# Transformer layer: dilated attention, retention, memory cross-attention, gated feed-forward

A Trainium2 kernel in Tile, and a series of changes to it. Each change is traced through the code, then its result is given.

The kernel runs one hybrid layer for 512 tokens on one core, with most matrix products done as three float32r matmuls over high and low halves made by `split`. Weights stream through `load` and `take` into pairs of `u` tiles, and activations, scores and transposed blocks share the same twenty slots of `up`. TensorE fills eight `ps` banks, ScalarE and VectorE evacuate them, GpSimd does SBUF elementwise work, and small `work` and `small` tiles carry intermediates. Python lists such as `fill` and the function `weave` fix the code order in which projections, retention heads, attention heads and memory steps are issued. All waits are generated from tile accesses, and a slot is freed once the last access to its tile is done.

## The inputs

The reference program's inputs, by name, type and shape:

~~~text
x: float32 [1, 512, 1024]
mem: float32 [1, 256, 1024]
pre_mix_g: float32 [1, 1024]
post_mix_g: float32 [1, 1024]
w_in: float32 [1, 1024, 3584]
attn_gn_g: float32 [1, 512]
ret_gn_g: float32 [1, 512]
w_out: float32 [1, 1024, 1024]
pre_mem_g: float32 [1, 1024]
post_mem_g: float32 [1, 1024]
mem_norm_g: float32 [1, 1024]
w_q_mem: float32 [1, 1024, 1024]
w_kv_mem: float32 [1, 1024, 2048]
w_o_mem: float32 [1, 1024, 1024]
pre_ffn_g: float32 [1, 1024]
post_ffn_g: float32 [1, 1024]
w_gate_up: float32 [1, 1024, 5632]
w_down: float32 [1, 2816, 1024]
~~~

## The kernel

This version passes the check below.

~~~python
import math
from contextlib import ExitStack
import numpy as np
import concourse.bass as bass
import concourse.tile as tile
from concourse import mybir
from concourse.masks import make_identity
from concourse._compat import with_exitstack
F32 = mybir.dt.float32
F32R = mybir.dt.float32r
BF16 = mybir.dt.bfloat16
I32 = mybir.dt.int32
AF = mybir.ActivationFunctionType
ALU = mybir.AluOpType
AX = mybir.AxisListType
P = 128
D = 1024
S = 512
NM = 256
KT = D // P
TB = S // P
AH, AD = 8, 64
RH, RD = 4, 128
ROT = 16
XH, XD = 4, 256
FF = 2816
FT = FF // P
EPS = 1e-6
GN_EPS = 1e-5
PATTERNS = ((128, 1), (512, 4), (2048, 16))
NEG = -1.0e30
@with_exitstack
def hybrid_layer(ctx, tc, t, out):
    nc = tc.nc
    cp = ctx.enter_context(tc.tile_pool(name="cp", bufs=1))
    up = ctx.enter_context(tc.tile_pool(name="up", bufs=20))
    rawp = ctx.enter_context(tc.tile_pool(name="rawp", bufs=2))
    wk = ctx.enter_context(tc.tile_pool(name="wk", bufs=4))
    sm = ctx.enter_context(tc.tile_pool(name="sm", bufs=4))
    psp = ctx.enter_context(tc.tile_pool(name="psp", bufs=8, space=bass.MemoryType.PSUM))
    cnt = [0]
    def uname(p):
        cnt[0] += 1
        return f"{p}{cnt[0]}"
    def bank(name):
        return psp.tile([P, 512], F32, tag="ps", name=uname(name))
    def unit(name, dt=F32):
        return up.tile([P, 2048], dt, tag="u", name=uname(name))
    def pair(name):
        return unit(name + "h", F32R), unit(name + "l", F32R)
    def work(name):
        return wk.tile([P, 512], F32, tag="w2k", name=uname(name))
    def row(name):
        return wk.tile([P, D], F32, tag="w4k", name=uname(name), bufs=2)
    def junk():
        return wk.tile([P, D], BF16, tag="junk", name=uname("junk"), bufs=1)
    def small(shape, name):
        big = math.prod(shape[1:]) > 8
        return sm.tile(shape, F32, tag="big" if big else "tiny", name=uname(name), bufs=2 if big else 32)
    def cut(pr, *idx):
        return pr[0][idx], pr[1][idx]
    def part(pr, c0, n):
        return pr[0][:, c0:c0 + n], pr[1][:, c0:c0 + n]
    def mm3(o, sta, mov, start, stop):
        (sh, sl), (mh, ml) = sta, mov
        nc.tensor.matmul(o, lhsT=sh, rhs=mh, start=start, stop=False)
        nc.tensor.matmul(o, lhsT=sh, rhs=ml, start=False, stop=False)
        nc.tensor.matmul(o, lhsT=sl, rhs=mh, start=False, stop=stop)
    def split(src, hi, lo, scale=None):
        if scale is None:
            nc.scalar.copy(hi, src)
            nc.vector.tensor_sub(lo, src, hi.bitcast(F32))
        else:
            nc.scalar.mul(hi, src, scale)
            nc.vector.scalar_tensor_tensor(lo, src, scale, hi.bitcast(F32), op0=ALU.mult, op1=ALU.subtract)
    chunks = [(name, i) for name, idx in (
        ("w_in", range(14)), ("w_kv", range(8)), ("w_out", (2, 3, 0, 1)), ("w_q", range(4)), ("w_o", range(4)),
        ("w_gu", range(FT)), ("w_dn", range(FT // 2))) for i in idx]
    loaded = {}
    def load(pieces=1):
        key = chunks.pop(0)
        src = t[key[0]][key[1]]
        raw = rawp.tile([P, 2048], F32, tag="raw", name=uname("raw"))
        w = pair("w")
        n = 2048 // pieces
        for i in range(pieces):
            c = slice(i * n, (i + 1) * n)
            nc.sync.dma_start(raw[:, c], src[:, c])
        n = 2048 // max(2, pieces)
        for i in range(max(2, pieces)):
            c = slice(i * n, (i + 1) * n)
            split(raw[:, c], w[0][:, c], w[1][:, c])
        loaded[key] = w
    def take(name, i, ahead=2):
        while (name, i) not in loaded:
            load()
        while chunks and len(loaded) - 1 < ahead:
            load()
        return loaded.pop((name, i))
    def ahead(name, i):
        while (name, i) in chunks:
            load()
    def rsqrt(v, n, name):
        y = small([P, n], name + "y")
        w = small([P, n], name + "w")
        if n == 1:
            nv = small([P, 1], name + "n")
            nc.vector.tensor_scalar(y.bitcast(I32), v.bitcast(I32), -0.5, 1597463007.0, op0=ALU.mult, op1=ALU.add)
            nc.vector.tensor_scalar_mul(nv, v, -0.5)
            for _ in range(3):
                nc.vector.tensor_scalar(w, y, y, nv, op0=ALU.mult, op1=ALU.mult)
                nc.vector.tensor_scalar(y, w, 1.5, y, op0=ALU.add, op1=ALU.mult)
            return y
        nc.vector.tensor_scalar(y.bitcast(I32), v.bitcast(I32), -0.5, 1597463007.0, op0=ALU.mult, op1=ALU.add)
        for _ in range(3):
            nc.vector.tensor_mul(w, y, y)
            nc.vector.scalar_tensor_tensor(w, w, -0.5, v, op0=ALU.mult, op1=ALU.mult)
            nc.vector.scalar_tensor_tensor(y, w, 1.5, y, op0=ALU.add, op1=ALU.mult)
        return y
    def row_rstd(rows, n, width, name, eps=EPS):
        ss = small([P, n], name + "s")
        for i, r in enumerate(rows):
            nc.scalar.activation(junk()[:, :width], r, AF.Square, accum_out=ss[:, i:i + 1])
        v = small([P, n], name + "v")
        nc.vector.tensor_scalar(v, ss, 1.0 / width, eps, op0=ALU.mult, op1=ALU.add)
        return rsqrt(v, n, name)
    def load_rows(name):
        x = [unit("x") for _ in range(2)]
        for i in range(2):
            nc.sync.dma_start(x[i].rearrange("p (b d) -> p b d", b=2),
                              t["x"][i * 256:(i + 1) * 256, :].rearrange("(b p) d -> p b d", p=P))
        return [x[b // 2][:, (b % 2) * D:(b % 2 + 1) * D] for b in range(TB)]
    def load_gain(name):
        g = wk.tile([P, D], F32, tag="g", name=uname("g"), bufs=2)
        src = t[name]
        nc.sync.dma_start(g, bass.AP(tensor=src.tensor, offset=src.offset, ap=[[0, P], [1, D]]))
        return g
    def bcast_row(col, n, dst):
        ps = bank("bc")
        for b in range(n):
            dg = wk.tile([P, P], F32, tag="diag", name=uname("diag"), bufs=1)
            nc.vector.tensor_scalar_mul(dg, ident, col[:, b:b + 1])
            nc.tensor.matmul(ps[:, b * P:(b + 1) * P], lhsT=ones, rhs=dg, start=True, stop=True)
        nc.vector.tensor_copy(dst, ps[:, :n * P])
    gT = cp.tile([P, 3, KT], F32, name="gT")
    nc.sync.dma_start(gT, t["gT"])
    hT = [pair("hT") for _ in range(2)]
    def hx(k, c0, n):
        return part(hT[k // 4], (k % 4) * S + c0, n)
    def load_xT(k):
        raw = work("xraw")
        nc.sync.dma_start(raw, t["xT"][:, k, :])
        split(raw, *hx(k, 0, S), gT[:, 0, k:k + 1])
    ident = cp.tile([P, P], F32, name="ident")
    ones = cp.tile([P, P], F32, name="ones")
    nc.gpsimd.memset(ones, 1.0)
    make_identity(nc, ident)
    load_xT(0)
    load(4)
    load_xT(1)
    load_xT(2)
    load_xT(3)
    load(2)
    for k in range(4, KT):
        load_xT(k)
    load()
    x = load_rows("x")
    load()
    w_rqk = [take("w_in", i, 0) for i in range(4)]
    rope = unit("rope").rearrange("p (c s) -> p c s", c=4)
    nc.sync.dma_start(rope, t["rope"])
    warm = bank("warm")
    for _ in range(12):
        nc.tensor.matmul(warm[:, :P], lhsT=ones, rhs=ones, start=True, stop=True)
    rqT, rkT = unit("rqT"), unit("rkT")
    pss = [bank("rqk") for _ in range(8)]
    def rqk(f, k):
        w = w_rqk[k // 2]
        mm3(pss[f], part(w, (k % 2) * D + f * P, P), hx(k, 0, S), k == 0, k == KT - 1)
    for k in range(4):
        for f in range(8):
            rqk(f, k)
    rstd0 = row_rstd(x, TB, D, "r0")
    rbc = None
    for f in range(8):
        for k in range(4, KT):
            rqk(f, k)
        ps = pss[f]
        if rbc is None:
            sc = work("sc")
            nc.scalar.copy(sc, ps)
            ps = sc
            pss[0] = None
            rbc = work("rbc")
            bcast_row(rstd0, TB, rbc)
            for i in range(4):
                nc.gpsimd.tensor_mul(rope[:, i, :], rope[:, i, :], rbc)
        dst = (rqT if f % 2 == 0 else rkT)[:, (f // 2) * S:(f // 2 + 1) * S]
        t1, t2 = work("t1"), work("t2")
        nc.vector.tensor_mul(t1, ps, rope[:, 0, :])
        nc.vector.tensor_mul(t2[0:64], ps[64:128], rope[64:128, 1, :])
        nc.vector.tensor_mul(t2[64:128], ps[0:64], rope[0:64, 1, :])
        nc.gpsimd.tensor_add(dst, t1, t2)
    w_rqk.clear()
    def tok_proj(c0, name, evict):
        ws = []
        def one(b):
            if b == 0:
                ws[:] = [take("w_in", c0, 1), take("w_in", c0 + 1, 2)]
            ps = bank(name)
            for k in range(KT):
                mm3(ps, hx(k, b * P, P), part(ws[k // 4], (k % 4) * 512, 512), k == 0, k == KT - 1)
            if b == TB - 1:
                ws.clear()
            evict(b, ps)
        return [lambda b=b: one(b) for b in range(TB)]
    rv, rg = unit("rv"), unit("rg")
    def evict_rv(b, ps):
        nc.scalar.mul(rv[:, b * 512:(b + 1) * 512], ps, rstd0[:, b:b + 1])
    def evict_rg(b, ps):
        nc.scalar.activation(rg[:, b * 512:(b + 1) * 512], ps, AF.Silu, scale=rstd0[:, b:b + 1])
    for f in tok_proj(4, "rv", evict_rv):
        f()
    decay = unit("decay").rearrange("p (h s) -> p h s", h=RH)
    nc.sync.dma_start(decay, t["decay"])
    lmask = cp.tile([P, S], F32, name="lmask")
    nc.sync.dma_start(lmask, t["lmask"])
    for f in tok_proj(6, "rg", evict_rg):
        f()
    yT = {}
    def yx(k, c0, n):
        return part(yT[k // 4], (k % 4) * S + c0, n)
    def y_transposed(src, k):
        if k // 4 not in yT:
            yT[k // 4] = pair("yT")
        ps = bank("yt")
        for b in range(TB):
            c = b * 512 + (k % 4) * P
            nc.tensor.transpose(ps[:, b * P:(b + 1) * P], src[:, c:c + P], ident)
        split(ps, *yx(k, 0, S), gT[:, 2, k:k + 1])
    off = [0, 512, 1024, 896]
    inn = {}
    def ret_inner(h):
        u = unit("innT")
        inn[h] = []
        for m in range(TB):
            n = S - m * P
            ps = bank("inn")
            nc.tensor.matmul(ps[:, :n], lhsT=rkT[:, h * S + m * P:h * S + (m + 1) * P],
                             rhs=rqT[:, h * S + m * P:(h + 1) * S], start=True, stop=True)
            it = u[:, off[m]:off[m] + n]
            nc.vector.tensor_mul(it, ps[:, :n], decay[:, h, :n])
            inn[h].append(it)
    def ret_outer(h):
        ro = bank("ro")
        st = small([P, TB, 6], "rst")
        mv = small([P, TB, 2], "rmv")
        for b in range(TB):
            for m in range(b + 1):
                nc.tensor.matmul(ro[:, b * P:(b + 1) * P], lhsT=inn[h][m][:, (b - m) * P:(b - m + 1) * P],
                                 rhs=rv[:, m * 512 + h * RD:m * 512 + (h + 1) * RD],
                                 start=m == 0, stop=m == b)
        del inn[h]
        for b in range(TB):
            nc.vector.bn_stats(st[:, b, :], ro[:, b * P:(b + 1) * P])
        for b in range(TB):
            nc.vector.bn_aggr(mv[:, b, :], st[:, b, :])
        v = small([P, TB], "rvv")
        nc.vector.tensor_scalar(v, mv[:, :, 1], GN_EPS, None, op0=ALU.add)
        rs = rsqrt(v, TB, "rr")
        z = work("rz")
        for b in range(TB):
            nc.vector.tensor_scalar(z[:, b * P:(b + 1) * P], ro[:, b * P:(b + 1) * P], mv[:, b, 0:1], rs[:, b:b + 1],
                                    op0=ALU.subtract, op1=ALU.mult)
        rgh = rg.rearrange("p (b h d) -> p b h d", b=TB, h=RH)[:, :, h, :]
        nc.gpsimd.tensor_mul(rgh, z.rearrange("p (b d) -> p b d", b=TB), rgh)
    def ret_out(h):
        y_transposed(rg, 4 + h)
    qk = [unit("qk", F32R) for _ in range(4)]
    kl = unit("kl", F32R)
    av = unit("av")
    ha, hb = slice(0, 64), slice(64, 128)
    def split_q(f, v):
        for i, (h, g) in enumerate(((ha, hb), (hb, ha))):
            o = qk[f][:, i * S:(i + 1) * S]
            nc.scalar.copy(o[h], v[h])
            nc.vector.tensor_sub(o[g], v[h], o[h].bitcast(F32))
    def split_k(f, v):
        for i, (h, g) in enumerate(((ha, hb), (hb, ha))):
            o = qk[f][:, (2 + i) * S:(3 + i) * S]
            nc.scalar.copy(o[h], v[h])
            nc.vector.tensor_sub(kl[h, f * S:(f + 1) * S], v[h], o[h].bitcast(F32))
            nc.scalar.copy(o[g], o[h].bitcast(F32))
    hr = ROT // 2
    swap = [*range(hr, ROT), *range(hr), *range(ROT, 32)]
    def head_proj(c0, store, name):
        ws = {}
        def one(f):
            if f % 2 == 0:
                ws[0] = take("w_in", c0 + f // 2)
            w = ws[0]
            ps = bank(name)
            for k in range(KT):
                mm3(ps, part(w, k * 256 + (f % 2) * P, P), hx(k, 0, S), k == 0, k == KT - 1)
            t1, t2 = work("t1"), work("t2")
            nc.vector.tensor_mul(t1, ps, rope[:, 2, :])
            nc.vector.stream_shuffle(t2, ps, swap)
            nc.gpsimd.tensor_mul(t2, t2, rope[:, 3, :])
            nc.gpsimd.tensor_add(t1, t1, t2)
            store(f, t1)
        return [lambda f=f: one(f) for f in range(4)]
    def evict_av(b, ps):
        nc.scalar.mul(av[:, b * 512:(b + 1) * 512], ps, rstd0[:, b:b + 1])
    scale = AD ** -0.5
    poff = [512 + 384, 1024, 512, 0]
    sbank = [(2, 0), (2, 256), (1, 0), (0, 0)]
    pts, pTs, oTb, lsum = {}, {}, {}, {}
    ya = unit("ya")
    def att_scores(h):
        pr, hh = h // 2, h % 2
        rows = slice(hh * 64, hh * 64 + 64)
        if hh == 0:
            lsum[pr] = small([P, TB, 2], "al")
        l = lsum[pr]
        pt = unit("p")
        mx = small([P, TB], "amx")
        nm = small([P, TB], "anm")
        bk = [bank("s") for _ in range(3)]
        for qb in (3, 2, 0, 1):
            n = (qb + 1) * P
            nn = max(n, 256)
            c = qk[pr][:, hh * S + qb * P:hh * S + (qb + 1) * P]
            ps = bk[sbank[qb][0]][:, sbank[qb][1]:sbank[qb][1] + nn]
            nc.tensor.matmul(ps, lhsT=c, rhs=qk[pr][:, (2 + hh) * S:(2 + hh) * S + nn], start=True, stop=False)
            nc.tensor.matmul(ps, lhsT=c[rows], rhs=kl[rows, pr * S:pr * S + nn], start=False, stop=True)
            nc.vector.tensor_tensor_reduce(pt[:, poff[qb]:poff[qb] + n], ps[:, :n], lmask[:, S - n:S], scale,
                                           -3.0e38, ALU.add, ALU.max, mx[:, qb:qb + 1])
        nc.vector.tensor_scalar_mul(nm, mx, -1.0)
        for qb in (3, 2, 0, 1):
            c = slice(poff[qb], poff[qb] + (qb + 1) * P)
            nc.scalar.activation(pt[:, c], pt[:, c], AF.Exp, bias=nm[:, qb:qb + 1], scale=1.0,
                                 accum_out=l[:, qb, hh:hh + 1])
        pts[h] = pt
    def att_transposes(h):
        pt = pts.pop(h)
        u = unit("pT")
        bk = [bank("ptr") for _ in range(3)]
        for kb in (0, 1, 3, 2):
            ps = bk[off[kb] // 512]
            for qb in range(kb, TB):
                o = off[kb] % 512 + (qb - kb) * P
                nc.tensor.transpose(ps[:, o:o + P], pt[:, poff[qb] + kb * P:poff[qb] + (kb + 1) * P], ident)
        nc.scalar.copy(u[:, 0:512], bk[0])
        nc.vector.tensor_copy(u[:, 512:1024], bk[1])
        nc.scalar.copy(u[:, 1024:1280], bk[2][:, :256])
        pTs[h] = u
    def att_values(h):
        pr, hh = h // 2, h % 2
        rows = slice(hh * 64, hh * 64 + 64)
        if hh == 0:
            oTb[pr] = bank("oT")
        u = pTs.pop(h)
        for kb in range(TB):
            nc.tensor.matmul(oTb[pr][rows, kb * P:S], lhsT=av[:, kb * 512 + h * AD:kb * 512 + (h + 1) * AD],
                             rhs=u[:, off[kb]:off[kb] + S - kb * P], start=kb == 0, stop=kb == TB - 1)
        if hh == 1:
            ot = work("ot")
            nc.scalar.copy(ot, oTb.pop(pr))
            oTb[pr] = ot
    def att_norm(pr):
        ot = oTb.pop(pr)
        l = lsum.pop(pr)
        ps = bank("otr")
        for b in range(TB):
            nc.tensor.transpose(ps[:, b * P:(b + 1) * P], ot[:, b * P:(b + 1) * P], ident)
        sq = work("sq")
        nc.scalar.activation(sq, ps, AF.Square)
        ss = small([P, TB, 2], "ass")
        nc.vector.tensor_reduce(ss, sq.rearrange("p (b h d) -> p b h d", b=TB, h=2), axis=AX.X, op=ALU.add)
        l2 = small([P, TB, 2], "al2")
        nc.vector.tensor_mul(l2, l, l)
        nc.vector.tensor_scalar_mul(l2, l2, EPS)
        v = small([P, TB * 2], "avv")
        nc.vector.scalar_tensor_tensor(v.rearrange("p (b h) -> p b h", b=TB), ss, 1.0 / AD, l2,
                                       op0=ALU.mult, op1=ALU.add)
        rs = rsqrt(v, TB * 2, "ar").rearrange("p (b h) -> p b h", b=TB)
        y = ya.rearrange("p (b q h d) -> p b q h d", b=TB, q=4, h=2)[:, :, pr]
        nc.vector.tensor_tensor(y,
                                ps.rearrange("p (b h d) -> p b h d", b=TB, h=2),
                                rs[:, :, :, None].to_broadcast([P, TB, 2, AD]), op=ALU.mult)
    def att_out(pr):
        y_transposed(ya, pr)
    mem = {}
    def mem_prepare():
        raw = rawp.tile([P, KT, NM], F32, tag="raw", name=uname("memTr"))
        nc.sync.dma_start(raw, t["memT"])
        m = pair("memT")
        for k in range(KT):
            split(raw[:, k, :], *part(m, k * NM, NM), gT[:, 1, k:k + 1])
        mem["T"] = m
        mem["k"], mem["v"] = pair("kT"), pair("vm")
    def mem_stats():
        mrow = rawp.tile([P, 2, D], F32, tag="raw", name=uname("mrow"))
        nc.sync.dma_start(mrow, t["mem"].rearrange("(b p) d -> p b d", p=P))
        mem["r"] = row_rstd([mrow[:, b, :] for b in range(2)], 2, D, "rm")
        mem["bc"] = cp.tile([P, NM], F32, name="mbc")
        bcast_row(mem["r"], 2, mem["bc"])
    def mem_keys(f):
        if f % 2 == 0:
            mem["w"] = take("w_kv", f // 2, 1)
        ps = bank("mk")
        for k in range(KT):
            mm3(ps[:, :NM], part(mem["w"], k * 256 + (f % 2) * P, P), part(mem["T"], k * NM, NM), k == 0, k == KT - 1)
        kf = work("kf")
        nc.vector.tensor_mul(kf[:, :NM], ps[:, :NM], mem["bc"])
        hi, lo = part(mem["k"], f * NM, NM)
        nc.scalar.copy(hi, kf[:, :NM])
        nc.gpsimd.tensor_sub(lo, kf[:, :NM], hi.bitcast(F32))
    def mem_values(c, b):
        if b == 0:
            mem["w"] = [take("w_kv", 4 + 2 * c + i, i) for i in range(2)]
        ps = bank("mv")
        for k in range(KT):
            mm3(ps, part(mem["T"], k * NM + b * P, P), part(mem["w"][k // 4], (k % 4) * 512, 512), k == 0, k == KT - 1)
        vf = work("vf")
        nc.scalar.mul(vf, ps, mem["r"][:, b:b + 1])
        hi, lo = part(mem["v"], b * D + c * 512, 512)
        nc.scalar.copy(hi, vf)
        nc.gpsimd.tensor_sub(lo, vf, hi.bitcast(F32))
    def weave(main, fill, every):
        main, fill = list(main), list(fill)
        done = 0
        for i, m in enumerate(main):
            m()
            while fill and done < (i + 1) * every:
                fill.pop(0)()
                done += 1
        return fill
    def steps(n, stages):
        r = []
        for i in range(n + len(stages) - 1):
            for s, fn in enumerate(stages):
                if 0 <= i - s < n:
                    r.append(lambda fn=fn, j=i - s: fn(j))
        return r
    aq = head_proj(8, split_q, "aq")
    ak = head_proj(10, split_k, "ak")
    mem_stats()
    rest = weave(steps(RH, [ret_inner, ret_outer]), aq + ak, 0.75)
    avs = tok_proj(12, "av", evict_av)
    for f in rest:
        f()
    avs[0]()
    att_scores(0)
    avs[1]()
    avs[2]()
    att_scores(1)
    avs[3]()
    mem_prepare()
    fill = [lambda f=f: mem_keys(f) for f in range(8)] + [lambda c=c, b=b: mem_values(c, b) for c in range(2) for b in range(2)]
    def filler(n=1):
        for _ in range(n):
            if fill:
                fill.pop(0)()
    for i in range(AH):
        att_transposes(i)
        if i:
            filler()
        if i % 2 == 0 and i >= 2:
            att_norm(i // 2 - 1)
        if i + 2 < AH:
            att_scores(i + 2)
        if i % 3 == 2:
            filler()
        att_values(i)
    x = load_rows("x")
    g1 = load_gain("post_mix_g")
    ret_out(0)
    att_norm(3)
    ret_out(1)
    filler()
    ret_out(2)
    ret_out(3)
    for p in range(3):
        att_out(p)
    ahead("w_out", 2)
    filler(9)
    att_out(3)
    w_out = {c: take("w_out", c, 0) for c in (2, 3, 0, 1)}
    def residual(pss, b, g):
        ss = small([P, 2], "ps")
        z = row("z")
        v = small([P, 1], "pv")
        for n in range(2):
            c = slice(n * 512, (n + 1) * 512)
            nc.scalar.activation(junk()[:, :512], pss[n], AF.Square, accum_out=ss[:, n:n + 1])
            if n == 0:
                nc.vector.tensor_scalar(v, ss[:, 0:1], 1.0 / D, EPS, op0=ALU.mult, op1=ALU.add)
            else:
                nc.vector.tensor_scalar(v, ss[:, 1:2], 1.0 / D, v, op0=ALU.mult, op1=ALU.add)
            nc.vector.tensor_mul(z[:, c], pss[n], g[:, c])
        rs = rsqrt(v, 1, "pr")
        for n in range(2):
            c = slice(n * 512, (n + 1) * 512)
            nc.vector.scalar_tensor_tensor(x[b][:, c], z[:, c], rs, x[b][:, c], op0=ALU.mult, op1=ALU.add)
    def normed(b, g):
        rs = row_rstd([x[b]], 1, D, "nr")
        h = row("h")
        nc.vector.scalar_tensor_tensor(h, x[b], rs, g, op0=ALU.mult, op1=ALU.mult)
        return h
    def transposed(src, dst, nt, c0):
        for half in range(2):
            ps = bank("tp")
            for j in range(4):
                k = half * 4 + j
                nc.tensor.transpose(ps[:, j * P:(j + 1) * P], src[:, k * P:(k + 1) * P], ident)
            d = [a.rearrange("p (k s) -> p k s", s=nt)[:, half * 4:half * 4 + 4, c0:c0 + P] for a in dst(half)]
            split(ps.rearrange("p (k s) -> p k s", k=4), *d)
    order = (4, 5, 6, 7, 0, 1, 2, 3)
    def out_proj(bs, lhs, ws, ks, name, outer):
        pss = {b: [bank(name) for _ in range(2)] for b in bs}
        def one(b, n, i):
            k = ks[i]
            mm3(pss[b][n], lhs(k, b), part(ws[k // 2], (k % 2) * D + n * 512, 512), i == 0, i == KT - 1)
        for c in range(outer):
            for b in bs:
                for n in range(2):
                    for i in (2 * c, 2 * c + 1):
                        one(b, n, i)
        for b in bs:
            for n in range(2):
                for i in range(2 * outer, KT):
                    one(b, n, i)
        return pss
    def y_lhs(k, b):
        return yx(k, b * P, P)
    g2 = load_gain("pre_mem_g")
    HT = 2
    h2 = {}
    def mix_half(hf):
        bs = (2 * hf, 2 * hf + 1)
        pss = out_proj(bs, y_lhs, w_out, order, "o1", 2)
        hs = []
        for b in bs:
            residual(pss[b], b, g1)
            hs.append(normed(b, g2))
        return hs
    def to_half(hs, hf, store):
        p = pair("hh")
        for i, h in enumerate(hs):
            transposed(h, lambda half: p, 256, i * P)
        store[hf] = p
    hs0 = mix_half(0)
    hs1 = mix_half(1)
    w_out.clear()
    wq = [take("w_q", c, 0) for c in range(4)]
    to_half(hs0, 0, h2)
    qT, pT, oT = {}, {}, {}
    def query(hf, f):
        if f == 0:
            qT[hf] = pair("qT")
        ps = bank("q")
        for k in range(KT):
            mm3(ps[:, :256], part(wq[f // 2], k * 256 + (f % 2) * P, P), part(h2[hf], k * 256, 256), k == 0, k == KT - 1)
        split(ps[:, :256], *part(qT[hf], f * 256, 256))
    xs = XD ** -0.5
    pms = {}
    def x_scores(b):
        hf, c0 = b // 2, (b % 2) * P
        pm = row("pm")
        l = small([P, XH], "xl")
        mx = small([P, XH], "xm")
        nm = small([P, XH], "xn")
        rl = small([P, XH], "xr")
        kT = mem["k"]
        for hp in range(2):
            ps = bank("xs")
            for h in (2 * hp, 2 * hp + 1):
                for d in range(2):
                    f = 2 * h + d
                    mm3(ps[:, (h % 2) * NM:(h % 2 + 1) * NM], part(qT[hf], f * 256 + c0, P), part(kT, f * NM, NM),
                        d == 0, d == 1)
            c = slice(2 * hp, 2 * hp + 2)
            nc.vector.tensor_reduce(mx[:, c], ps.rearrange("p (h m) -> p h m", h=2), axis=AX.X, op=ALU.max)
            nc.vector.tensor_scalar_mul(nm[:, c], mx[:, c], -xs)
            for h in (2 * hp, 2 * hp + 1):
                nc.scalar.activation(pm[:, h * NM:(h + 1) * NM], ps[:, (h % 2) * NM:(h % 2 + 1) * NM], AF.Exp,
                                     bias=nm[:, h:h + 1], scale=xs, accum_out=l[:, h:h + 1])
            nc.vector.reciprocal(rl[:, c], l[:, c])
            for h in (2 * hp, 2 * hp + 1):
                m = slice(h * NM, (h + 1) * NM)
                nc.vector.tensor_scalar_mul(pm[:, m], pm[:, m], rl[:, h:h + 1])
        pms[b] = pm
    def x_transposes(b):
        hf = b // 2
        if b % 2 == 0:
            pT[hf] = pair("xpT")
        transposed(pms.pop(b), lambda half: pT[hf], 256, (b % 2) * P)
    def x_values(hf):
        oT[hf] = pair("oTx")
        v = mem["v"]
        for f in range(8):
            h = f // 2
            ps = bank("xo")
            for m in range(2):
                mm3(ps[:, :256], part(v, m * D + f * P, P), part(pT[hf], (2 * h + m) * 256, 256), m == 0, m == 1)
            split(ps[:, :256], *part(oT[hf], f * 256, 256))
        del pT[hf]
    def o_lhs(k, b):
        return part(oT[b // 2], k * 256 + (b % 2) * P, P)
    for f in range(8):
        query(0, f)
    to_half(hs1, 1, h2)
    for f in range(4):
        query(1, f)
    x_scores(0)
    query(1, 4)
    query(1, 5)
    x_scores(1)
    query(1, 6)
    query(1, 7)
    h2.clear()
    wo = [take("w_o", c, 0) for c in range(4)]
    g3 = load_gain("post_mem_g")
    x_transposes(0)
    x_scores(2)
    x_transposes(1)
    x_scores(3)
    x_values(0)
    x_transposes(2)
    nat = tuple(range(KT))
    g4 = load_gain("pre_ffn_g")
    h3 = [pair("h3") for _ in range(2)]
    def mem_block(b):
        residual(out_proj((b,), o_lhs, wo, nat, "o2", 0)[b], b, g3)
        return normed(b, g4)
    def h3_block(h, b):
        transposed(h, lambda half: [a.rearrange("p (k s) -> p k s", k=4) for a in h3[half]], S, b * P)
    def to_h3(h, b):
        for half in range(2):
            ps = bank("tp")
            for j in range(4):
                k = half * 4 + j
                nc.tensor.transpose(ps[:, j * P:(j + 1) * P], h[:, k * P:(k + 1) * P], ident)
            d = [a.rearrange("p (k s) -> p k s", k=4)[:, :, b * P:(b + 1) * P] for a in h3[half]]
            split(ps.rearrange("p (k s) -> p k s", k=4), *d)
    h = mem_block(0)
    x_transposes(3)
    x_values(1)
    ha = mem_block(1)
    to_h3(h, 0)
    hb = mem_block(2)
    to_h3(ha, 1)
    hc = mem_block(3)
    af = []
    def gx(k, c0, n):
        return part(h3[k // 4], (k % 4) * S + c0, n)
    def gate_up(w, pg, pu, c0, n):
        for j, ps in enumerate((pg, pu)):
            for k in range(KT):
                mm3(ps[:, c0:c0 + n], part(w, k * 256 + j * P, P), gx(k, c0, n), k == 0, k == KT - 1)
    def swish(f, pg, pu):
        sg = work("sg")
        nc.scalar.activation(sg, pg, AF.Silu)
        if f % 4 == 0:
            af.append(unit("af"))
        nc.vector.tensor_mul(af[-1][:, (f % 4) * S:(f % 4 + 1) * S], sg, pu)
    first = []
    for f in range(2):
        w, pg, pu = take("w_gu", f), bank("g"), bank("u")
        gate_up(w, pg, pu, 0, 256)
        if f == 0:
            to_h3(hb, 2)
        first.append((w, pg, pu))
    to_h3(hc, 3)
    for f, (w, pg, pu) in enumerate(first):
        gate_up(w, pg, pu, 256, 256)
        swish(f, pg, pu)
    first.clear()
    for f in range(2, FT):
        w, pg, pu = take("w_gu", f), bank("g"), bank("u")
        gate_up(w, pg, pu, 0, S)
        swish(f, pg, pu)
    g5 = load_gain("post_ffn_g")
    aT = {}
    def split_a(i):
        hi, lo = pair("a")
        for j in range(min(4, FT - 4 * i)):
            c = slice(j * S, (j + 1) * S)
            nc.scalar.copy(hi[:, c], af[i][:, c])
            nc.gpsimd.tensor_sub(lo[:, c], af[i][:, c], hi[:, c].bitcast(F32))
        aT[i] = hi, lo
    pss = [[bank("dn") for _ in range(2)] for _ in range(TB)]
    NL = 4
    def down(b, n, k, w):
        mm3(pss[b][n], part(aT[k // 4], (k % 4) * S + b * P, P), part(w, (k % 2) * D + n * 512, 512),
            k == 0, k == FT - 1)
    for c in range(FT // 2 - NL):
        if c % 2 == 0:
            split_a(c // 2)
        w = take("w_dn", c)
        for b in range(TB):
            for n in range(2):
                for k in (2 * c, 2 * c + 1):
                    down(b, n, k, w)
    for i in range(len(af)):
        if i not in aT:
            split_a(i)
    ws = [take("w_dn", c, 0) for c in range(FT // 2 - NL, FT // 2)]
    for b in range(TB):
        for n in range(2):
            for k in range(FT - 2 * NL, FT):
                down(b, n, k, ws[(k - (FT - 2 * NL)) // 2])
        residual(pss[b], b, g5)
        for n in range(2):
            c = slice(n * 512, (n + 1) * 512)
            nc.sync.dma_start(out[b * P:(b + 1) * P, c], x[b][:, c])
def _constants():
    f = np.float32
    pos = np.arange(S).astype(f)
    def table(dim, theta):
        inv = (f(theta) ** (-(np.arange(0, dim, 2).astype(f) / f(dim)))).astype(f)
        ang = pos[:, None] * inv[None, :]
        return np.cos(ang).astype(f), np.sin(ang).astype(f)
    rope = np.zeros((P, 4, S), f)
    cos, sin = table(RD, 10000.0)
    rope[:64, 0], rope[64:, 0] = cos.T, cos.T
    rope[:64, 1], rope[64:, 1] = sin.T, -sin.T
    cos, sin = table(ROT, 500000.0)
    rope[:, 2] = 1.0
    for r in (0, 64):
        rope[r:r + 8, 2], rope[r + 8:r + 16, 2] = cos.T, cos.T
        rope[r:r + 8, 3], rope[r + 8:r + 16, 3] = -sin.T, sin.T
    log_g = np.log(f(1.0) - f(2.0) ** (f(-5.0) - np.arange(RH, dtype=f))).astype(f)
    rel = np.arange(S, dtype=f)[None, :] - np.arange(P, dtype=f)[:, None]
    decay = np.where(rel[:, None, :] >= 0, np.exp(log_g[None, :, None] * np.maximum(rel, 0)[:, None, :]), 0)
    decay = decay * RD ** -0.5
    d = np.arange(P)[:, None] + (S - P) - np.arange(S)[None, :]
    cnt = sum(((d >= 0) & (d <= w) & (d % r == 0)).astype(np.int64) for w, r in PATTERNS)
    lmask = np.where(cnt > 0, np.log(np.maximum(cnt, 1)) / AD ** -0.5, NEG)
    return {"rope": rope, "decay": np.ascontiguousarray(decay, f), "lmask": np.ascontiguousarray(lmask, f)}
def _layout(inp):
    a = {k: np.asarray(v) for k, v in inp.items()}
    def cols(w, c0):
        return w[:, c0:c0 + 256].reshape(KT, P, 256).transpose(1, 0, 2).reshape(P, 2048)
    def tiles(w, ca, cb):
        return np.concatenate([w[:, ca:ca + P].reshape(KT, P, P), w[:, cb:cb + P].reshape(KT, P, P)], axis=2) \
            .transpose(1, 0, 2).reshape(P, 2048)
    def wide(w, c0, half):
        return w[half * 512:(half + 1) * 512, c0:c0 + 512].reshape(4, P, 512).transpose(1, 0, 2).reshape(P, 2048)
    def rows(w):
        n = w.shape[0] // 256
        return w.reshape(n, 2, P, w.shape[1]).transpose(0, 2, 1, 3).reshape(n, P, 2048)
    wi = a["w_in"][0]
    rqk = np.concatenate([wi[:, c0 + h * P:c0 + (h + 1) * P] for h in range(RH) for c0 in (1536, 2048)], axis=1)
    w_in = list(rows(rqk))
    for c0 in (2560, 3072):
        w_in += [wide(wi, c0, 0), wide(wi, c0, 1)]
    for c0 in (0, 512):
        w_in += [cols(wi, c0), cols(wi, c0 + 256)]
    w_in += [wide(wi, 1024, 0), wide(wi, 1024, 1)]
    kv = a["w_kv_mem"][0]
    w_kv = [cols(kv, 256 * c) for c in range(4)]
    for c0 in (1024, 1536):
        w_kv += [wide(kv, c0, 0), wide(kv, c0, 1)]
    gu = a["w_gate_up"][0]
    w_gu = [tiles(gu, f * P, FF + f * P) for f in range(FT)]
    x = a["x"][0]
    mem = a["mem"][0]
    gT = np.stack([a["pre_mix_g"][0], a["mem_norm_g"][0],
                   np.concatenate([a["attn_gn_g"][0], a["ret_gn_g"][0]])])
    return {
        "x": x, "xT": x.T.reshape(KT, P, S).transpose(1, 0, 2),
        "mem": mem, "memT": mem.T.reshape(KT, P, NM).transpose(1, 0, 2),
        "gT": gT.reshape(3, KT, P).transpose(2, 0, 1),
        "w_in": np.stack(w_in), "w_kv": np.stack(w_kv), "w_out": rows(a["w_out"][0]),
        "w_q": np.stack([cols(a["w_q_mem"][0], 256 * c) for c in range(4)]), "w_o": rows(a["w_o_mem"][0]),
        "w_gu": np.stack(w_gu), "w_dn": rows(a["w_down"][0]),
        "post_mix_g": a["post_mix_g"], "pre_mem_g": a["pre_mem_g"], "post_mem_g": a["post_mem_g"],
        "pre_ffn_g": a["pre_ffn_g"], "post_ffn_g": a["post_ffn_g"],
    }
def kernel(**inputs):
    import concourse.bacc as _bacc
    import concourse.tile as _tile
    from concourse.bass_utils import run_bass_kernel_spmd as _run
    nc = _bacc.Bacc("TRN2", target_bir_lowering=False, num_devices=1)
    arrays, aps = {}, {}
    for name, v in {**_layout(inputs), **_constants()}.items():
        v = np.ascontiguousarray(v)
        arrays[f"in_{name}"] = v
        aps[name] = nc.dram_tensor(f"in_{name}", v.shape, mybir.dt.from_np(v.dtype), kind="ExternalInput").ap()
    out = nc.dram_tensor("out_0", (S, D), F32, kind="ExternalOutput").ap()
    with _tile.TileContext(nc) as tc:
        hybrid_layer(tc, aps, out)
    r = _run(nc, [arrays], core_ids=[0])
    return r.results[0]["out_0"].reshape(1, S, D)
~~~

## The check

Each version is built for the chip and then run in the instruction-level simulator with its race detector on. The run must end, and the outputs must be finite and agree with the reference within bounds. A version can fail by a data race (a PSUM bank conflict among them), a semaphore race, a deadlock, NaN or inf, wrong values, a read of memory that it has not written, or a refusal by the build. The simulator fills memory that was never written with NaN and refuses most reads of bytes that still belong to an earlier tile. Tile gives a tile its slot at its first write; tiles of one tag take their slots in the order in which the code first writes them, while other ready work may be reordered; a deadlock over slots is found when the kernel is built.

## Change 1, to the kernel above

~~~diff
--- before.py
+++ after.py
@@ -464,8 +464,7 @@
                 fill.pop(0)()
     for i in range(AH):
         att_transposes(i)
-        if i:
-            filler()
+        filler()
         if i % 2 == 0 and i >= 2:
             att_norm(i // 2 - 1)
         if i + 2 < AH:
~~~

The guard `if i:` in the attention loop is removed, so `filler()` also runs after `att_transposes(0)` and every later entry of `fill` moves one call earlier. Two things are to be checked: whether the twenty `u` slots of `up` can be granted in code order with `mem_keys(0)` placed before `att_scores(2)`, and whether every `mem_keys` and `mem_values` entry still runs before `x_scores` and `x_values`.

After `mem_prepare()` the held `u` slots are `rg` 1, `qk[1]` to `qk[3]` 3, `kl` 1, `av` 1, two `pt`, the `memT` pair 2 and `w_kv` chunks 0 and 1 with 4: 14, because `avs[3]` was the last reader of `hT` and the value weights. `att_transposes(0)` adds one tile. `mem_keys(0)` calls `take("w_kv", f // 2, 1)` with two chunks loaded, so it loads nothing and adds only the `kT` pair. `att_scores(2)` adds one `pt`: 18, even with nothing freed inside the iteration.

Counted alike, iterations 1 to 7 reach 18, 18, 18, 17, 17, 18 and 17. After the loop, `x`, both `yT` pairs, `w_kv` 7 and one `w_out` chunk raise 10 to 20. Code order can be granted.

`fill` has 8 + 4 = 12 entries. The loop takes 8, plus two under `if i % 3 == 2:`. The `filler()` after `ret_out(1)` takes the eleventh and `filler(9)` the twelfth. Both stand before `x_scores` and `x_values`.

Verdict: it passes the check.

Result: the version passed the check.

## Change 2, on top of change 1

~~~diff
--- before.py
+++ after.py
@@ -56,7 +56,7 @@
         return wk.tile([P, D], BF16, tag="junk", name=uname("junk"), bufs=1)
     def small(shape, name):
         big = math.prod(shape[1:]) > 8
-        return sm.tile(shape, F32, tag="big" if big else "tiny", name=uname(name), bufs=2 if big else 32)
+        return sm.tile(shape, F32, tag="big" if big else "tiny", name=uname(name), bufs=2 if big else 40)
     def cut(pr, *idx):
         return pr[0][idx], pr[1][idx]
     def part(pr, c0, n):
@@ -135,13 +135,15 @@
         src = t[name]
         nc.sync.dma_start(g, bass.AP(tensor=src.tensor, offset=src.offset, ap=[[0, P], [1, D]]))
         return g
-    def bcast_row(col, n, dst):
+    def bcast_row(col, n, name):
+        dst = work(name)
         ps = bank("bc")
         for b in range(n):
-            dg = wk.tile([P, P], F32, tag="diag", name=uname("diag"), bufs=1)
+            dg = wk.tile([P, P], F32, tag="diag", name=uname("diag"), bufs=2)
             nc.vector.tensor_scalar_mul(dg, ident, col[:, b:b + 1])
             nc.tensor.matmul(ps[:, b * P:(b + 1) * P], lhsT=ones, rhs=dg, start=True, stop=True)
-        nc.vector.tensor_copy(dst, ps[:, :n * P])
+        nc.vector.tensor_copy(dst[:, :n * P], ps[:, :n * P])
+        return dst[:, :n * P]
     gT = cp.tile([P, 3, KT], F32, name="gT")
     nc.sync.dma_start(gT, t["gT"])
     hT = [pair("hT") for _ in range(2)]
@@ -191,8 +193,7 @@
             nc.scalar.copy(sc, ps)
             ps = sc
             pss[0] = None
-            rbc = work("rbc")
-            bcast_row(rstd0, TB, rbc)
+            rbc = bcast_row(rstd0, TB, "rbc")
             for i in range(4):
                 nc.gpsimd.tensor_mul(rope[:, i, :], rope[:, i, :], rbc)
         dst = (rqT if f % 2 == 0 else rkT)[:, (f // 2) * S:(f // 2 + 1) * S]
@@ -291,8 +292,6 @@
             nc.scalar.copy(o[h], v[h])
             nc.vector.tensor_sub(kl[h, f * S:(f + 1) * S], v[h], o[h].bitcast(F32))
             nc.scalar.copy(o[g], o[h].bitcast(F32))
-    hr = ROT // 2
-    swap = [*range(hr, ROT), *range(hr), *range(ROT, 32)]
     def head_proj(c0, store, name):
         ws = {}
         def one(f):
@@ -304,8 +303,9 @@
                 mm3(ps, part(w, k * 256 + (f % 2) * P, P), hx(k, 0, S), k == 0, k == KT - 1)
             t1, t2 = work("t1"), work("t2")
             nc.vector.tensor_mul(t1, ps, rope[:, 2, :])
-            nc.vector.stream_shuffle(t2, ps, swap)
-            nc.gpsimd.tensor_mul(t2, t2, rope[:, 3, :])
+            for q in range(4):
+                a, b = slice(q * 32, q * 32 + 32), slice((q ^ 1) * 32, (q ^ 1) * 32 + 32)
+                nc.vector.tensor_mul(t2[a], ps[b], rope[b, 3, :])
             nc.gpsimd.tensor_add(t1, t1, t2)
             store(f, t1)
         return [lambda f=f: one(f) for f in range(4)]
@@ -398,13 +398,11 @@
         for k in range(KT):
             split(raw[:, k, :], *part(m, k * NM, NM), gT[:, 1, k:k + 1])
         mem["T"] = m
-        mem["k"], mem["v"] = pair("kT"), pair("vm")
-    def mem_stats():
         mrow = rawp.tile([P, 2, D], F32, tag="raw", name=uname("mrow"))
         nc.sync.dma_start(mrow, t["mem"].rearrange("(b p) d -> p b d", p=P))
         mem["r"] = row_rstd([mrow[:, b, :] for b in range(2)], 2, D, "rm")
-        mem["bc"] = cp.tile([P, NM], F32, name="mbc")
-        bcast_row(mem["r"], 2, mem["bc"])
+        mem["bc"] = bcast_row(mem["r"], 2, "mbc")
+        mem["k"], mem["v"] = pair("kT"), pair("vm")
     def mem_keys(f):
         if f % 2 == 0:
             mem["w"] = take("w_kv", f // 2, 1)
@@ -445,7 +443,6 @@
         return r
     aq = head_proj(8, split_q, "aq")
     ak = head_proj(10, split_k, "ak")
-    mem_stats()
     rest = weave(steps(RH, [ret_inner, ret_outer]), aq + ak, 0.75)
     avs = tok_proj(12, "av", evict_av)
     for f in rest:
@@ -728,8 +725,8 @@
     cos, sin = table(ROT, 500000.0)
     rope[:, 2] = 1.0
     for r in (0, 64):
-        rope[r:r + 8, 2], rope[r + 8:r + 16, 2] = cos.T, cos.T
-        rope[r:r + 8, 3], rope[r + 8:r + 16, 3] = -sin.T, sin.T
+        rope[r:r + 8, 2], rope[r + 32:r + 40, 2] = cos.T, cos.T
+        rope[r:r + 8, 3], rope[r + 32:r + 40, 3] = sin.T, -sin.T
     log_g = np.log(f(1.0) - f(2.0) ** (f(-5.0) - np.arange(RH, dtype=f))).astype(f)
     rel = np.arange(S, dtype=f)[None, :] - np.arange(P, dtype=f)[:, None]
     decay = np.where(rel[:, None, :] >= 0, np.exp(log_g[None, :, None] * np.maximum(rel, 0)[:, None, :]), 0)
@@ -752,11 +749,14 @@
         return w.reshape(n, 2, P, w.shape[1]).transpose(0, 2, 1, 3).reshape(n, P, 2048)
     wi = a["w_in"][0]
     rqk = np.concatenate([wi[:, c0 + h * P:c0 + (h + 1) * P] for h in range(RH) for c0 in (1536, 2048)], axis=1)
+    dims = np.concatenate([np.arange(0, 8), np.arange(16, 40), np.arange(8, 16), np.arange(40, 64)])
+    perm = np.concatenate([h * AD + dims for h in range(AH)])
     w_in = list(rows(rqk))
     for c0 in (2560, 3072):
         w_in += [wide(wi, c0, 0), wide(wi, c0, 1)]
     for c0 in (0, 512):
-        w_in += [cols(wi, c0), cols(wi, c0 + 256)]
+        w = wi[:, c0:c0 + 512][:, perm]
+        w_in += [cols(w, 0), cols(w, 256)]
     w_in += [wide(wi, 1024, 0), wide(wi, 1024, 1)]
     kv = a["w_kv_mem"][0]
     w_kv = [cols(kv, 256 * c) for c in range(4)]
~~~

The change permutes the query and key columns to replace `stream_shuffle` with quadrant multiplies, folds `mem_stats` into `mem_prepare`, and moves `mbc` into a `w2k` tile. Two things are to be checked: whether `perm`, the `rope` rows and the `q ^ 1` slices pair each rotated dimension with its partner, and whether four `w2k` slots suffice while `mem["bc"]` lives until `mem_keys(7)`.

`dims` puts head dimensions 0-7 on rows 0-7, 16-39 on rows 8-31, 8-15 on rows 32-39 and 40-63 on rows 40-63. In each head the rotated dimension on row r, for r from 0 to 7, has its partner on row r + 32, in the quadrant that `q ^ 1` names. Row r of `t2` gets `ps` row r + 32 times -sin, row r + 32 gets row r times sin, plane 2 holds cos on both, and the rest of plane 3 is zero. Queries and keys share `perm`, so the score sums keep their terms.

`mbc` holds one `w2k` slot from `mem_prepare` to `mem_keys(7)` at i = 5. Meanwhile only one `ot` at a time waits for a later `att_norm`. Each `kf` and `sq` is last read inside the call that writes it, so two slots always come back to them from earlier code.

In bytes per partition, `cp` loses 1024 for `mbc`, a second `diag` slot adds 512 and eight `tiny` slots add 256. The pools shrink by 256.

Verdict: it passes the check.

Result: the version passed the check.

## Change 3, to the kernel above

~~~diff
--- before.py
+++ after.py
@@ -225,7 +225,8 @@
     nc.sync.dma_start(decay, t["decay"])
     lmask = cp.tile([P, S], F32, name="lmask")
     nc.sync.dma_start(lmask, t["lmask"])
-    for f in tok_proj(6, "rg", evict_rg):
+    rgs = tok_proj(6, "rg", evict_rg)
+    for f in rgs[:2]:
         f()
     yT = {}
     def yx(k, c0, n):
@@ -333,7 +334,10 @@
             ps = bk[sbank[qb][0]][:, sbank[qb][1]:sbank[qb][1] + nn]
             nc.tensor.matmul(ps, lhsT=c, rhs=qk[pr][:, (2 + hh) * S:(2 + hh) * S + nn], start=True, stop=False)
             nc.tensor.matmul(ps, lhsT=c[rows], rhs=kl[rows, pr * S:pr * S + nn], start=False, stop=True)
-            nc.vector.tensor_tensor_reduce(pt[:, poff[qb]:poff[qb] + n], ps[:, :n], lmask[:, S - n:S], scale,
+        for qb in (3, 2, 0, 1):
+            n = (qb + 1) * P
+            ps = bk[sbank[qb][0]][:, sbank[qb][1]:sbank[qb][1] + n]
+            nc.vector.tensor_tensor_reduce(pt[:, poff[qb]:poff[qb] + n], ps, lmask[:, S - n:S], scale,
                                            -3.0e38, ALU.add, ALU.max, mx[:, qb:qb + 1])
         nc.vector.tensor_scalar_mul(nm, mx, -1.0)
         for qb in (3, 2, 0, 1):
~~~

The gate projection is kept as the list `rgs`, whose first two entries are called, and `att_scores` issues all its matmuls before its reductions. Two things are to be checked: whether the scores of `qb` 0 in `bk[2]` survive the matmuls of `qb` 1 until they are reduced, and whether all four token blocks of `rg` are written before `ret_outer` reads them.

In `bk[2]` the scores of `qb` 0 lie in columns 0 to 255 and those of `qb` 1 in columns 256 to 511. The first matmul of `qb` 1 carries `start=True`. By the Trainium skill, page "PSUM — Partial Sum Buffer", that clears the bank's written bits and leaves its data, and the `qb` 0 group has already had its last matmul. The second loop therefore still reads whole scores, so this place holds.

`tok_proj(6, "rg", evict_rg)` returns four callables, one per token block. `for f in rgs[:2]:` calls those for b = 0 and 1, and `evict_rg` writes columns 0 to 1023 of the 2048 in `rg`. `ret_outer(0)` then forms `rgh` over all four blocks, and its `nc.gpsimd.tensor_mul` reads columns 1024 to 1151 and 1536 to 1663 as well.

Those bytes of the slot still belong to the tile that had it before `rg`. The simulator refuses the read; a chip would gate tokens 256 to 511 with leftover data.

Verdict: it reads memory that it has not written, or goes out of bounds.

Result: the version read memory that it had not written, or went out of bounds.

~~~text
RuntimeError: Attempt to read data for sbuf tensor rg71_472 (id: 69) accessed memory that's potentially conflicting with
  - wh73_474 (line 48, id: 71)
~~~

## Change 4, to the kernel above

~~~diff
--- before.py
+++ after.py
@@ -225,7 +225,8 @@
     nc.sync.dma_start(decay, t["decay"])
     lmask = cp.tile([P, S], F32, name="lmask")
     nc.sync.dma_start(lmask, t["lmask"])
-    for f in tok_proj(6, "rg", evict_rg):
+    rgs = tok_proj(6, "rg", evict_rg)
+    for f in rgs[:2]:
         f()
     yT = {}
     def yx(k, c0, n):
@@ -269,9 +270,12 @@
         nc.vector.tensor_scalar(v, mv[:, :, 1], GN_EPS, None, op0=ALU.add)
         rs = rsqrt(v, TB, "rr")
         z = work("rz")
+        nb = small([P, TB], "rnb")
+        nc.gpsimd.tensor_mul(nb, mv[:, :, 0], rs)
+        nc.gpsimd.tensor_scalar_mul(nb, nb, -1.0)
         for b in range(TB):
-            nc.vector.tensor_scalar(z[:, b * P:(b + 1) * P], ro[:, b * P:(b + 1) * P], mv[:, b, 0:1], rs[:, b:b + 1],
-                                    op0=ALU.subtract, op1=ALU.mult)
+            nc.scalar.activation(z[:, b * P:(b + 1) * P], ro[:, b * P:(b + 1) * P], AF.Identity,
+                                 bias=nb[:, b:b + 1], scale=rs[:, b:b + 1])
         rgh = rg.rearrange("p (b h d) -> p b h d", b=TB, h=RH)[:, :, h, :]
         nc.gpsimd.tensor_mul(rgh, z.rearrange("p (b d) -> p b d", b=TB), rgh)
     def ret_out(h):
@@ -293,6 +297,11 @@
             nc.scalar.copy(o[g], o[h].bitcast(F32))
     hr = ROT // 2
     swap = [*range(hr, ROT), *range(hr), *range(ROT, 32)]
+    late = []
+    def flush():
+        while late:
+            fn, f, v = late.pop()
+            fn(f, v)
     def head_proj(c0, store, name):
         ws = {}
         def one(f):
@@ -307,7 +316,8 @@
             nc.vector.stream_shuffle(t2, ps, swap)
             nc.gpsimd.tensor_mul(t2, t2, rope[:, 3, :])
             nc.gpsimd.tensor_add(t1, t1, t2)
-            store(f, t1)
+            flush()
+            late.append((store, f, t1))
         return [lambda f=f: one(f) for f in range(4)]
     def evict_av(b, ps):
         nc.scalar.mul(av[:, b * 512:(b + 1) * 512], ps, rstd0[:, b:b + 1])
@@ -333,7 +343,10 @@
             ps = bk[sbank[qb][0]][:, sbank[qb][1]:sbank[qb][1] + nn]
             nc.tensor.matmul(ps, lhsT=c, rhs=qk[pr][:, (2 + hh) * S:(2 + hh) * S + nn], start=True, stop=False)
             nc.tensor.matmul(ps, lhsT=c[rows], rhs=kl[rows, pr * S:pr * S + nn], start=False, stop=True)
-            nc.vector.tensor_tensor_reduce(pt[:, poff[qb]:poff[qb] + n], ps[:, :n], lmask[:, S - n:S], scale,
+        for qb in (3, 2, 0, 1):
+            n = (qb + 1) * P
+            ps = bk[sbank[qb][0]][:, sbank[qb][1]:sbank[qb][1] + n]
+            nc.vector.tensor_tensor_reduce(pt[:, poff[qb]:poff[qb] + n], ps, lmask[:, S - n:S], scale,
                                            -3.0e38, ALU.add, ALU.max, mx[:, qb:qb + 1])
         nc.vector.tensor_scalar_mul(nm, mx, -1.0)
         for qb in (3, 2, 0, 1):
@@ -445,8 +458,13 @@
         return r
     aq = head_proj(8, split_q, "aq")
     ak = head_proj(10, split_k, "ak")
+    ret_inner(0)
+    rgs[2]()
+    ret_inner(1)
+    rgs[3]()
     mem_stats()
-    rest = weave(steps(RH, [ret_inner, ret_outer]), aq + ak, 0.75)
+    rest = weave([lambda fn=fn, h=h: fn(h) for fn, h in ((ret_outer, 0), (ret_inner, 2), (ret_outer, 1), (ret_inner, 3),
+                                                         (ret_outer, 2), (ret_outer, 3))], aq + ak, 0.7)
     avs = tok_proj(12, "av", evict_av)
     for f in rest:
         f()
~~~

The last two gate blocks move between `ret_inner` calls, normalisation moves to `nc.scalar.activation`, head stores are deferred through `late`, and score reductions follow all score matmuls. Two things are to be checked: whether the twenty `u` slots suffice while the gate weights stay live across `ret_inner(0)` and `ret_inner(1)`, and whether every entry appended to `late` is stored before `att_scores` reads its `qk` and `kl` parts.

Before `ret_inner(0)` the held `u` slots are `hT` 4, `rope`, `rqT`, `rkT`, `rv`, `decay` and `rg` 6, and `w_in` chunks 6 to 9 with 8: 18. `ret_inner(0)` and `ret_inner(1)` make 20, and `rgs[3]()` then frees the four gate-weight slots. The count next reaches 20 at `ret_inner(3)`, after which `rqT`, `rkT` and `decay` go. That far, twenty slots suffice.

`flush()` is called inside `one` of `head_proj`, just before `late.append((store, f, t1))`, so each call stores the previous call's entry. Eight calls make eight appends and store seven. The eighth, `(split_k, 3, t1)`, is still in `late` when `avs[0]()` and `att_scores(0)` run, and `one` of `tok_proj` does not flush.

`split_q(3)` gave `qk[3]` columns 0 to 1023 only. At i = 4, `att_scores(6)` issues its first matmul with `rhs=qk[pr][:, (2 + hh) * S:(2 + hh) * S + nn]`, columns 1024 to 1535. Those bytes still belong to earlier tiles, so the read is refused; a chip would score against leftover data.

Verdict: it reads memory that it has not written, or goes out of bounds.

Result: the version read memory that it had not written, or went out of bounds.

~~~text
RuntimeError: Attempt to read data for sbuf tensor qk100_684 (id: 93) accessed memory that's potentially conflicting with
  - wl83_499 (line 48, id: 81)
  - innT140_879 (line 48, id: 121)
~~~

## Change 5, on top of change 2

~~~diff
--- before.py
+++ after.py
@@ -228,19 +228,16 @@
     nc.sync.dma_start(lmask, t["lmask"])
     for f in tok_proj(6, "rg", evict_rg):
         f()
-    yT = {}
+    yT = [pair("yT") for _ in range(2)]
     def yx(k, c0, n):
         return part(yT[k // 4], (k % 4) * S + c0, n)
     def y_transposed(src, k):
-        if k // 4 not in yT:
-            yT[k // 4] = pair("yT")
         ps = bank("yt")
         for b in range(TB):
-            c = b * 512 + (k % 4) * P
-            nc.tensor.transpose(ps[:, b * P:(b + 1) * P], src[:, c:c + P], ident)
+            nc.tensor.transpose(ps[:, b * P:(b + 1) * P], src[:, b * P:(b + 1) * P], ident)
         split(ps, *yx(k, 0, S), gT[:, 2, k:k + 1])
     off = [0, 512, 1024, 896]
-    inn = {}
+    inn, ret = {}, {}
     def ret_inner(h):
         u = unit("innT")
         inn[h] = []
@@ -274,9 +271,11 @@
             nc.vector.tensor_scalar(z[:, b * P:(b + 1) * P], ro[:, b * P:(b + 1) * P], mv[:, b, 0:1], rs[:, b:b + 1],
                                     op0=ALU.subtract, op1=ALU.mult)
         rgh = rg.rearrange("p (b h d) -> p b h d", b=TB, h=RH)[:, :, h, :]
-        nc.gpsimd.tensor_mul(rgh, z.rearrange("p (b d) -> p b d", b=TB), rgh)
+        y = work("ry")
+        nc.gpsimd.tensor_mul(y.rearrange("p (b d) -> p b d", b=TB), z.rearrange("p (b d) -> p b d", b=TB), rgh)
+        ret[h] = y
     def ret_out(h):
-        y_transposed(rg, 4 + h)
+        y_transposed(ret.pop(h), 4 + h)
     qk = [unit("qk", F32R) for _ in range(4)]
     kl = unit("kl", F32R)
     av = unit("av")
@@ -314,8 +313,7 @@
     scale = AD ** -0.5
     poff = [512 + 384, 1024, 512, 0]
     sbank = [(2, 0), (2, 256), (1, 0), (0, 0)]
-    pts, pTs, oTb, lsum = {}, {}, {}, {}
-    ya = unit("ya")
+    pts, pTs, oTb, lsum, ypair = {}, {}, {}, {}, {}
     def att_scores(h):
         pr, hh = h // 2, h % 2
         rows = slice(hh * 64, hh * 64 + 64)
@@ -384,12 +382,13 @@
         nc.vector.scalar_tensor_tensor(v.rearrange("p (b h) -> p b h", b=TB), ss, 1.0 / AD, l2,
                                        op0=ALU.mult, op1=ALU.add)
         rs = rsqrt(v, TB * 2, "ar").rearrange("p (b h) -> p b h", b=TB)
-        y = ya.rearrange("p (b q h d) -> p b q h d", b=TB, q=4, h=2)[:, :, pr]
-        nc.vector.tensor_tensor(y,
+        y = work("ya")
+        nc.vector.tensor_tensor(y.rearrange("p (b h d) -> p b h d", b=TB, h=2),
                                 ps.rearrange("p (b h d) -> p b h d", b=TB, h=2),
                                 rs[:, :, :, None].to_broadcast([P, TB, 2, AD]), op=ALU.mult)
+        ypair[pr] = y
     def att_out(pr):
-        y_transposed(ya, pr)
+        y_transposed(ypair.pop(pr), pr)
     mem = {}
     def mem_prepare():
         raw = rawp.tile([P, KT, NM], F32, tag="raw", name=uname("memTr"))
~~~

Each retention head and attention pair now writes its normalised output to its own `work` tile, which `y_transposed` reads in place of `rg` and `ya`. Two things are to be checked: whether the `b * P` columns that `y_transposed` reads match the layout of `ry` and `ya`, and whether four `w2k` slots serve all `work` tiles while `ret` and `ypair` entries await `ret_out` and `att_out`.

`ry` takes block b of `z` into columns b * 128 onward, and `ya` is viewed as `"p (b h d) -> p b h d"` with 2 * 64 columns per block. `y_transposed` reads `src[:, b * P:(b + 1) * P]`, which is that layout. This place holds.

`weave` with 0.75 gives the order `ret_outer(0)`, `ret_outer(1)`, `ret_outer(2)`, then the second key projection. Each `ret_outer` leaves its `ry` in `ret`, to be read by `ret_out` after the attention loop, so three of the four `w2k` slots are held. The projection's `t1` takes the fourth, and its `t2` waits.

`t1` is freed by `split_k(1, t1)`, after `nc.gpsimd.tensor_add(t1, t1, t2)`, which needs `t2`. A `ry` is freed by the transposes of `ret_out`, which write a `yt` bank. In `ps` order that bank follows the banks of `att_scores(2)`, whose first matmul reads the key half of `qk[1]`. That half is written by `split_k(1, t1)`, which needs `t2`. The circle is closed and no slot returns.

Verdict: it deadlocks.

Result: the version deadlocked.

~~~text
DeadlockException: Deadlock detected!
Tile g553_3463 (needed by I-3464, InstDMACopy from kernel.py::136) is waiting for a slot of tag 'g' of pool 'wk' (bufs=2); all of that tag's slots are held by g378_2259, g414_2443.
Tile t2179_1158 (needed by I-1160, InstTensorTensor from kernel.py::307) is waiting for a slot of tag 'w2k' of pool 'wk' (bufs=4); all of that tag's slots are held by ry135_891, ry154_991, ry176_1130, t1178_1157.
Tile p205_1342 (needed by I-1350, InstCustomDveAnt from kernel.py::334) is waiting for a slot of tag 'u' of pool 'up' (bufs=20); all of that tag's slots are held by av108_742, hTh1_75, hTh3_77, hTl2_76, hTl4_78, kl107_741, qk103_737, qk104_738, qk105_739, qk106_740, rg71_472, rope27_162, wh164_1044, wh189_1214, wh198_1300, wh201_1308, wl165_1045, wl190_1215, wl199_1301, wl202_1309.
[cut]
~~~

## Change 6, on top of change 2

~~~diff
--- before.py
+++ after.py
@@ -461,7 +461,8 @@
                 fill.pop(0)()
     for i in range(AH):
         att_transposes(i)
-        filler()
+        if i:
+            filler()
         if i % 2 == 0 and i >= 2:
             att_norm(i // 2 - 1)
         if i + 2 < AH:
~~~

The attention loop skips `filler()` at its first iteration again, so each entry of `fill` runs one call later. Two things are to be checked: whether four `w2k` slots serve `ot`, `sq`, `kf` and `vf` while `mem["bc"]` stays live until the later `mem_keys(7)`, and whether the remaining `filler` calls empty `fill` before `mem["k"]` and `mem["v"]` are read.

`mem_keys` entries now fall at i = 1 (0), 2 (1 and 2), 3 (3), 4 (4), 5 (5 and 6) and 6 (7), so `mem["bc"]` keeps one `w2k` slot until i = 6. The `ot` that `att_values` writes at i = 1, 3 or 5 is read by `att_norm` in the next iteration, one call later than that iteration's first `kf`, so one `ot` is open beside it. For `kf` of `mem_keys(7)` the open holders are `mbc` and the `ot` from i = 5, which leaves two slots. Each `kf`, `vf` and `sq` is last read inside its own call, so those two slots come back from earlier code. When `sq` of `att_norm(2)` is written, `mbc` has had its last read. The `u` tiles are written and read in the order of the printed kernel, which passes.

`fill` has 12 entries. The loop calls `filler()` seven times for i = 1 to 7 and twice more at i = 2 and 5: nine. The call after `ret_out(1)` takes the tenth, and `filler(9)` takes the last two. All of them precede `w_out = {`, and `x_scores` and `x_values` read `mem["k"]` and `mem["v"]` after that.

Verdict: it passes the check.

Result: the version passed the check.

## Change 7, on top of change 2

~~~diff
--- before.py
+++ after.py
@@ -443,44 +443,38 @@
         return r
     aq = head_proj(8, split_q, "aq")
     ak = head_proj(10, split_k, "ak")
-    rest = weave(steps(RH, [ret_inner, ret_outer]), aq + ak, 0.75)
+    rest = weave(steps(RH, [ret_inner, ret_outer, ret_out]), aq + ak, 0.5)
     avs = tok_proj(12, "av", evict_av)
     for f in rest:
         f()
     avs[0]()
     att_scores(0)
     avs[1]()
+    att_scores(1)
     avs[2]()
-    att_scores(1)
+    att_transposes(0)
     avs[3]()
     mem_prepare()
+    main = []
+    for i in range(AH):
+        if i + 2 < AH:
+            main.append(lambda h=i + 2: att_scores(h))
+        if i + 1 < AH:
+            main.append(lambda h=i + 1: att_transposes(h))
+        main.append(lambda h=i: att_values(h))
+        if i % 2 == 0 and i >= 2:
+            main.append(lambda p=i // 2 - 1: att_norm(p))
+        if i % 2 == 1 and i >= 3:
+            main.append(lambda p=i // 2 - 1: att_out(p))
     fill = [lambda f=f: mem_keys(f) for f in range(8)] + [lambda c=c, b=b: mem_values(c, b) for c in range(2) for b in range(2)]
-    def filler(n=1):
-        for _ in range(n):
-            if fill:
-                fill.pop(0)()
-    for i in range(AH):
-        att_transposes(i)
-        filler()
-        if i % 2 == 0 and i >= 2:
-            att_norm(i // 2 - 1)
-        if i + 2 < AH:
-            att_scores(i + 2)
-        if i % 3 == 2:
-            filler()
-        att_values(i)
+    rest = weave(main, fill, 0.3)
     x = load_rows("x")
     g1 = load_gain("post_mix_g")
-    ret_out(0)
+    rest.pop(0)()
     att_norm(3)
-    ret_out(1)
-    filler()
-    ret_out(2)
-    ret_out(3)
-    for p in range(3):
-        att_out(p)
     ahead("w_out", 2)
-    filler(9)
+    for f in rest:
+        f()
     att_out(3)
     w_out = {c: take("w_out", c, 0) for c in (2, 3, 0, 1)}
     def residual(pss, b, g):
~~~

The retention steps gain a `ret_out` stage, and the attention loop becomes a `main` list woven with `fill`, with transposes and `att_out` issued earlier. Two things are to be checked: whether the twenty `u` slots can be granted in code order with `yT[1]` first written among the `head_proj` steps, and whether each `att_out(p)` reads its columns of `ya` only after `att_norm(p)` wrote them.

`steps` now places `ret_out(0)` to `ret_out(3)` among the projections, so the `yT[1]` pair holds two `u` slots until `mix_half`; `rg` ends with `ret_out(3)`. After the projections the holders are `hT` 4, `qk` 4, `kl` 1, `yT[1]` 2 and `w_in` chunks 12 and 13 with 4: 15. `avs[0]()` adds two `w_kv` pairs and `av`: 20. The `pt` of `att_scores(0)` waits.

`hT` and the `w_in` chunks end with `avs[3]()`. Its bank follows, in `ps` order, the `ptr` banks of `att_transposes(0)`, whose first writers read that same `pt`. `w_kv` waits for `mem_keys`, also behind those banks. `qk[0]` ends with `att_scores(1)`, whose `qb` 1 matmul follows the `qb` 0 reduction in the shared `bk[2]`, and that reduction writes the next `pt`. `qk[1]` to `qk[3]`, `kl`, `av` and `yT[1]` have later readers still. No slot returns.

`main` appends `att_norm(p)` at i = 2p + 2 and `att_out(p)` at i = 2p + 3, on the same columns of `ya`. That order holds, but the slots stop the build.

Verdict: it deadlocks.

Result: the version deadlocked.

~~~text
DeadlockException: Deadlock detected!
Tile g546_3456 (needed by I-3457, InstDMACopy from kernel.py::136) is waiting for a slot of tag 'g' of pool 'wk' (bufs=2); all of that tag's slots are held by g377_2273, g407_2436.
Tile p204_1365 (needed by I-1373, InstCustomDveAnt from kernel.py::336) is waiting for a slot of tag 'u' of pool 'up' (bufs=20); all of that tag's slots are held by av104_738, hTh1_75, hTh3_77, hTl2_76, hTl4_78, kl103_737, qk100_734, qk101_735, qk102_736, qk99_733, wh170_1096, wh188_1237, wh197_1323, wh200_1331, wl171_1097, wl189_1238, wl198_1324, wl201_1332, yTh150_988, yTl151_989.
Tile raw275_1734 (needed by I-1737, InstDMACopy from kernel.py::88) is waiting for a slot of tag 'raw' of pool 'rawp' (bufs=2); all of that tag's slots are held by memTr223_1506, mrow226_1526.
[cut]
~~~
